# A change to a kernel

A Trainium2 kernel in raw Bass. Each change is traced through the code before it is run; then its result is given, and at the end why.

## The inputs

From the reference program:

~~~python
D_MODEL = 1024
BATCH = 1
SEQ = 512
DEPTH = 1
GRID_W = 64
CTX_LEN = 256
HY_WIDTH = 512
ML_HEADS = 4
ML_DK = 64
ML_DV = 128
ML_WIDTH = ML_HEADS * ML_DV
MIX_WIDTH = HY_WIDTH + ML_WIDTH
HY_COLS = 3 * HY_WIDTH
QK_COLS = ML_HEADS * ML_DK
N_GATES = 4 * ML_HEADS
ML_COLS = 2 * QK_COLS + 2 * ML_WIDTH + N_GATES
IN_COLS = HY_COLS + ML_COLS
SHORT_W = 3
FILTER_EMB = 33
FILTER_HIDDEN = 64
DECAY_TARGET = 1e-2
FAST_DECAY_PCT = 0.3
SLOW_DECAY_PCT = 1.5
CHUNK = 128
GATE_CAP = 15.0
N_EXPERTS = 16
EXPERT_FF = 2048
CAP_FACTOR = 2
EPS = 1e-6
kernel_name = 'hyena_mlstm_ec_moe_diffusion_block'
_drawn_inputs = setup_inputs
def setup_inputs(seed: int = 0) -> dict:
    key = jax.random.key(seed)
    ks = iter(jax.random.split(key, 40))
    def nrm(shape, scale):
        return scale * jax.random.normal(next(ks), shape, jnp.float32)
    D, E, F, H = D_MODEL, N_EXPERTS, EXPERT_FF, ML_HEADS
    f_bias = jnp.linspace(3.0, 6.0, H, dtype=jnp.float32)[None, :]
    ml_gate_b = jnp.concatenate([nrm((DEPTH, H), 0.1), f_bias + nrm((DEPTH, H), 0.1),
                                 nrm((DEPTH, H), 0.1), f_bias + nrm((DEPTH, H), 0.1)], axis=-1)
    return {
        'x': nrm((BATCH, SEQ, D), 1.0),
        'c': nrm((BATCH, D), 1.0),
        'ctx': nrm((BATCH, CTX_LEN, D), 1.0),
        'c_ctx': nrm((D,), 1.0),
        'w_mod': nrm((DEPTH, D, 6 * D), D ** -0.5),
        'b_mod': nrm((DEPTH, 6 * D), 0.01),
        'pre_norm1': 1.0 + nrm((DEPTH, D), 0.05),
        'post_norm1': 1.0 + nrm((DEPTH, D), 0.05),
        'pre_norm2': 1.0 + nrm((DEPTH, D), 0.05),
        'post_norm2': 1.0 + nrm((DEPTH, D), 0.05),
        'w_in': nrm((DEPTH, D, IN_COLS), D ** -0.5),
        'conv_w': nrm((DEPTH, SHORT_W, HY_COLS), SHORT_W ** -0.5),
        'conv_b': nrm((DEPTH, HY_COLS), 0.01),
        'filt_w1': nrm((DEPTH, FILTER_EMB, FILTER_HIDDEN), FILTER_EMB ** -0.5),
        'filt_b1': nrm((DEPTH, FILTER_HIDDEN), 0.1),
        'filt_w2': nrm((DEPTH, FILTER_HIDDEN, FILTER_HIDDEN), FILTER_HIDDEN ** -0.5),
        'filt_b2': nrm((DEPTH, FILTER_HIDDEN), 0.1),
        'filt_w3': nrm((DEPTH, FILTER_HIDDEN, FILTER_HIDDEN), FILTER_HIDDEN ** -0.5),
        'filt_b3': nrm((DEPTH, FILTER_HIDDEN), 0.1),
        'filt_w4': nrm((DEPTH, FILTER_HIDDEN, 2 * HY_WIDTH), 0.02),
        'filt_freq': 1.0 + nrm((DEPTH, FILTER_HIDDEN), 0.05),
        'hyena_bias': nrm((DEPTH, HY_WIDTH), 0.5),
        'ml_gate_b': ml_gate_b,
        'ml_norm': 1.0 + nrm((DEPTH, ML_WIDTH), 0.05),
        'w_out': nrm((DEPTH, MIX_WIDTH, D), MIX_WIDTH ** -0.5),
        'w_router': nrm((DEPTH, D, E), D ** -0.5),
        'w_exp_gate': nrm((DEPTH, E, D, F), D ** -0.5),
        'w_exp_up': nrm((DEPTH, E, D, F), D ** -0.5),
        'w_exp_down': nrm((DEPTH, E, F, D), F ** -0.5),
    }
def setup_inputs(seed=0):
    import zlib
    import numpy as np
    out = dict(_drawn_inputs(seed))
    spreads = {}
    factors = {'post_norm2': 2.71}
    for name, (base, spread) in spreads.items():
        noise = np.random.default_rng([zlib.crc32(name.encode()), seed]).standard_normal(out[name].shape)
        drawn = base * np.exp(spread * noise) if base else spread * noise
        out[name] = jnp.asarray(drawn.astype(out[name].dtype))
    for name, factor in factors.items():
        out[name] = (out[name] * factor).astype(out[name].dtype)
    return out
~~~

## The kernel

This version passes the check below. Parts that the changes do not touch are left out, as marked.

~~~python
import math
from contextlib import ExitStack
import numpy as np
import concourse.bass as bass
from concourse import mybir
F32 = mybir.dt.float32
ALU = mybir.AluOpType
ACT = mybir.ActivationFunctionType
AX = mybir.AxisListType
D, L, LC = 1024, 512, 256
P = 128
KD = D // P
NLT, NCT = L // P, LC // P
# ... lines 14 to 17 left out
E, FF, CAP = 16, 2048, 64
# ... lines 19 to 24 left out
CH = 512
# ... lines 26 to 37 left out
def shape_constants():
# ... lines 39 to 47 left out
    cst[:, C_SUM:C_SUM + E] = i[:, None] % 32 == np.arange(E)[None, :]
# ... lines 49 to 58 left out
    pe = np.concatenate([np.broadcast_to(er[:, None, :], (rows, GRID_W, D // 2)),
                         np.broadcast_to(ec[None, :, :], (rows, GRID_W, D // 2))], axis=-1)
# ... lines 61 to 68 left out
    dl = np.ascontiguousarray(np.broadcast_to(deltas[None, :], (P, HY)).astype(np.float32))
# ... lines 70 to 82 left out
def pair_rows(k):
    return slice(2 * P * (k // 2) + k % 2, 2 * P * (k // 2 + 1), 2)
def block_kernel(nc, A, out):
    ctx = ExitStack()
    with ctx:
# ... lines 88 to 103 left out
        x3 = xl[:, :].rearrange("p (c n) -> p c n", c=NLT)
# ... lines 105 to 107 left out
        aff2 = col[:, 168:184].rearrange("p (w k) -> p w k", w=2)
# ... lines 109 to 113 left out
        slotm = col[:, 204:268].rearrange("p (e c) -> p e c", e=E)
        affr = col[:, 268:332].rearrange("p (e c) -> p e c", e=E)
# ... lines 116 to 190 left out
        mrow = fr[:, 3072:3584]
        gt = moe[:, 3584:4352]
        xst = moe[:, 0:1024].rearrange("p (k n) -> p k n", k=KD)
        sil = moe[:, 1024:2048].rearrange("p (b n) -> p b n", b=2)
        hid = moe[:, 2048:3072].rearrange("p (b n) -> p b n", b=2)
        hdt = moe[:, 3072:4096].rearrange("p (b n) -> p b n", b=2)
        hdl = moe[:, 0:1024].rearrange("p (b n) -> p b n", b=2)
        ye = moe[:, 4096:5120]
        psel = moe[:, 5120:5632].rearrange("p (c n) -> p c n", c=NLT)
        pw = fr[:, 2048:2560].rearrange("p (c n) -> p c n", c=NLT)
# ... lines 201 to 206 stand in the diff
        wra = slot(2, 2304, 2560).rearrange("p (k e) -> p k e", k=KD)
        lgp = slot(2, 0, 512)
        junk = moe[:, 0:1024]
        x1t = yacc[:, :].rearrange("p (k t) -> p k t", k=KD)
        lg = fr[:, 512:576].rearrange("p (c e) -> p c e", c=NLT)
        mx4 = fr[:, 576:580]
        sm4 = fr[:, 580:584]
        rc4 = fr[:, 584:588]
        aft = fr[:, 592:656].rearrange("p (c e) -> p c e", c=NLT)
        wka = fr[:, 1024:1280]
# ... lines 217 to 222 left out
        keep = fr[:, 3216:3216 + NSQ * E]
        mks = fr[:, 3360:3360 + NSQ * E]
        mke = mks.rearrange("p (e n) -> p e n", n=NSQ)
        sums = fr[:, 1792:1792 + NSQ * E]
        rk2 = fr[:, 656:784].rearrange("p (e w c) -> p e w c", e=E, w=2)
# ... lines 228 to 230 left out
        d_taps, d_dft, d_inv, d_fw = map(sem, ["d_taps", "d_dft", "d_inv", "d_fw"])
        d_x, d_pos, d_ctx, d_row, d_gate, d_wr = map(sem, ["d_x", "d_pos", "d_ctx", "d_row", "d_gate", "d_wr"])
        d_home = [sem(f"d_home{i}") for i in range(3)]
        d_w = [sem(f"d_w{i}") for i in range(2)]
        d_ring = [sem(f"d_ring{i}") for i in range(NSLOT)]
        d_out = sem("d_out")
        names = ["p_vt", "p_fil", "p_kf", "p_ksp", "p_w", "p_modt", "p_g1", "p_htl", "p_htc", "p_gt",
                 "p_gtr", "p_dec", "p_lgp", "a_lgp", "p_hy", "p_utr", "p_qk", "p_kc", "p_ktr", "p_v",
                 "p_st", "p_o", "p_usp", "p_inv", "p_sc", "p_mb", "p_num", "p_ytr", "p_y", "p_h2", "p_lg",
                 "p_aft", "p_th", "p_rk", "p_xs", "p_gu", "p_pwt", "p_ht", "p_dn", "p_sca", "v_ch",
# ... lines 241 to 247 stand in the diff
                 "a_pwt", "a_ye", "a_hdt", "a_fsd", "g_ms", "g_zero", "g_kw", "g_sel", "g_cp"]
        S = {n: sem(n) for n in names}
        SLOT_OF = [3, 7, 6, 5, 0, 1, 4, 2]
        NPAIR = E // 2
        TILES = []
        for e2 in range(2):
            for q in range(4):
                TILES += [("g", 4 * e2 + q), ("u", 4 * e2 + q)]
            TILES += [("d", 4 * e2 + q) for q in range(4)]
        NTI = len(TILES)
# ... lines 258 to 260 left out
        FIRST_BANK = [6, 7, 4, 5]
        def ring_turn(i, first):
            return i - sum(n < i for n in OWN_HOME) if first else i - len(OWN_HOME)
# ... lines 264 to 293 left out
        def _(sp):
            def rows(dst, r, src, n):
                sp.dma_start(dst[r:r + n, :], src.rearrange("(a b) -> a b", b=P)).then_inc(d_vec2, 16)
# ... lines 297 to 309 left out
            def weight(n):
# ... lines 311 to 314 left out
                dst = slot(at)
                if kind == "m":
                    r, kp = divmod(i, 4)
                    src = w_mod[kp * 2 * P:(kp + 1) * 2 * P, r * 2048:(r + 1) * 2048]
                    dst = dst.rearrange("p (k n) -> p k n", k=2)
                elif kind == "i":
                    src, dst = w_in[:, i * CH:(i + 1) * CH], dst.rearrange("p (k n) -> p k n", k=KD)
                else:
                    src, dst = w_out[:, i * CH:(i + 1) * CH], dst.rearrange("p (k n) -> p k n", k=KD)
                sp.dma_start(dst, src.rearrange("(k p) n -> p k n", p=P)).then_inc(d_w[at], 16)
# ... lines 325 to 334 left out
            def expert_tile(i, pair, order=TILES):
                kind, st = order[i]
                e2, q = divmod(st, 4)
                first = isinstance(pair, int) and pair == 0
                r = ring_turn(i, first) % NSLOT
                dst, loaded = slot(SLOT_OF[r]), d_ring[r]
                if first and i in OWN_HOME:
                    dst, loaded = OWN_HOME[i], d_home[list(OWN_HOME).index(i)]
                ex = 2 * pair + e2
                if kind == "d":
# ... lines 345 to 350 stand in the diff
                    src = src.rearrange("o (p k) n -> p (o k) n", p=P)
                    dst = dst.rearrange("p (k n) -> p k n", k=2)
                sp.dma_start(dst, src).then_inc(loaded, 16)
            def used(i, pair, order=TILES):
                kind, st = order[i]
                if kind == "d":
                    sp.wait_ge(S["p_dn"], 8 * pair + st + 1)
                else:
                    sp.wait_ge(S["p_gu"], 16 * pair + 2 * st + (1 if kind == "g" else 2))
            for n in range(len(LOADS)):
                if n == 2:
                    sp.dma_start(cx, A["ctx"][0].rearrange("(c p) n -> p c n", p=P)).then_inc(d_ctx, 16)
                    sp.dma_start(x3, A["x"][0].rearrange("(c p) n -> p c n", p=P)).then_inc(d_x, 16)
# ... lines 364 to 383 left out
            sp.dma_start(wr.rearrange("p (a b) e -> p a (b e)", b=2), A["w_router"][0].rearrange("(a p b) e -> p a (b e)", p=P, b=2)).then_inc(d_wr, 16)
            sp.wait_ge(S["p_num"], NH * NLT)
            sp.wait_ge(S["v_hn"], NLT)
            expert_tile(6, 0)
            sp.wait_ge(S["p_w"], len(DONE))
            expert_tile(4, 0)
            expert_tile(5, 0)
            expert_tile(7, 0)
            sp.wait_ge(S["p_lg"], NLT)
            sp.wait_ge(S["p_g1"], 5)
# ... lines 394 to 400 stand in the diff
                if i + NSLOT < NTI - 1:
                    expert_tile(i + NSLOT, 0)
                else:
                    expert_tile(i + NSLOT - (NTI - 1), 1)
            with sp.Fori(1, NPAIR - 1) as j:
                for i in range(NTI):
                    used(i, j)
                    expert_tile((i + NSLOT) % NTI, j if i + NSLOT < NTI else j + 1)
            for i in range(NTI - NSLOT):
                used(i, NPAIR - 1, LAST)
# ... lines 411 to 420 left out
        def _(pool):
# ... lines 422 to 451 left out
            def combination(j, first):
# ... lines 453 to 457 left out
                if not first:
# ... lines 459 to 463 left out
            pool.wait_ge(S["v_slot"], 2)
# ... lines 465 to 470 left out
        def _(pe):
            mm, tr = nc.tensor.matmul, nc.tensor.transpose
# ... lines 473 to 482 left out
            for n in range(3):
# ... lines 484 to 487 left out
                for half in range(2):
# ... lines 489 to 493 left out
                    x = mm(B[2][r, (n % 2) * LC:(n % 2 + 1) * LC], w, src, start=True, stop=True)
# ... lines 495 to 503 left out
            for n, (w, c) in enumerate(TAPS):
# ... lines 505 to 508 left out
                mm(B[b][:, :], fh[r, (c % 2) * P:(c % 2 + 1) * P], fws[r, w, :], start=True, stop=True)\
# ... lines 510 to 517 left out
            def mod_tile(i):
# ... lines 519 to 522 left out
                for k in range(2):
                    for n in range(4):
                        x = mm(B[2][32 * n:32 * n + 32, :], cpad[:, 2 * kp + k, :], w[:, k, n * CH:(n + 1) * CH],
# ... lines 526 to 528 left out
            def mod_row(r):
                pe.wait_ge(S["v_mod"], r * KD)
                take(2)
                for n in range(4):
                    x = mm(B[2][32 * n:32 * n + 32, :], cst[:, C_ONE:C_ONE + 32], racc[:, n * CH:(n + 1) * CH],
# ... lines 534 to 536 left out
            def mod_turn(r, b):
                pe.wait_ge(S["v_mrow"], r + 1)
                take(b)
                for q in range(4):
                    x = tr(B[b][:, q * P:(q + 1) * P], mrow[:, pair_rows(q) if r else slice(q * P, (q + 1) * P)], idn)
                x.then_inc(S["p_modt"], 1)
                users[b] = (S["v_aff"], r + 1)
            def gate_rows(g, n0, b0):
                pe.wait_ge(S["v_grow"], g + 1)
                for h in range(2):
                    take(b0 + h)
                    row = 32 * (n0 + h)
                    mm(B[b0 + h][:, :], ident[:, row:row + 1].to_broadcast([P, P]), (mrow, prow)[g][:, :],
# ... lines 550 to 557 left out
            def spectrum(n, src, p_done, odd_used, even_used, banks):
                kc, w = divmod(n, 2)
                banks[n] = []
                for odd in (1, 0):
                    b = next_bank()
                    for c in (2 * odd, 2 * odd + 1):
                        x = mm(B[b][:, :], dft[:, w, c, kc * P:(kc + 1) * P], src(w, c), start=(c % 2 == 0), stop=(c % 2 == 1))
# ... lines 565 to 597 left out
            for k in range(KD):
                for n in range(3):
                    x = mm(B[0][32 * n:32 * n + 16, 0:LC], wgate_sb[:, k, :], ht[:, k, n * LC:(n + 1) * LC],
# ... lines 601 to 603 left out
            def hyena_tile(i, between=None):
                w = weights("i", i).rearrange("p (k n) -> p k n", k=KD)
                for m in range(NCH):
                    b = next_bank()
                    for k in range(KD):
                        x = mm(B[b][:, :], w[:, k, m * P:(m + 1) * P], ht[:, k, LC:], start=(k == 0), stop=(k == KD - 1))
# ... lines 610 to 629 left out
            mm(B[0][:, 0:24], cst[:, C_UP:C_UP + P], lf[:, 0, :, :], start=True, stop=True)
            mm(B[0][:, 32:56], cst[:, C_LO:C_LO + P], lf[:, 1, :, :], start=True, stop=True)
            mm(B[0][:, 64:88], ones, lf[:, 0, :, :], start=True, stop=True)
            mm(B[0][:, 96:120], ones, lf[:, 1, :, :], start=True, stop=True).then_inc(S["p_dec"], 1)
# ... lines 634 to 643 left out
            mm(B[0][:, 64:128], mrow_t[0:64, 0:1].to_broadcast([64, P]), upper(64),
# ... lines 645 to 647 left out
            for m in range(4):
                b = next_bank()
                for k in range(KD):
                    x = mm(B[b][:, :], w[:, k, m * P:(m + 1) * P], ht[:, k, LC:], start=(k == 0), stop=(k == KD - 1))
# ... lines 652 to 659 left out
            def context_keys(c):
                b = next_bank()
                for k in range(KD):
                    x = mm(B[b][:, 0:QK], ht[:, k, c * P:(c + 1) * P], w[:, k, QK:2 * QK], start=(k == 0), stop=(k == KD - 1))
# ... lines 664 to 687 left out
            def product_spectrum(n):
                usp_bank[n] = []
                for odd in (1, 0):
                    b, c = next_bank(), 2 * (n // 2) + odd
                    mm(B[b][:, :], dft[:, n % 2, c, 0:P], us[:, c, :], start=True, stop=True).then_inc(S["p_usp"], 1)
# ... lines 693 to 699 left out
            def inverse(m):
# ... lines 701 to 705 left out
                for wv in range(2):
                    x = mm(B[b][:, t], folded(c, wv)[:, i * P:(i + 1) * P], idft[:, wv, c, :], start=(wv == 0), stop=(wv == 1))
# ... lines 708 to 712 left out
            for t in range(NTT):
# ... lines 714 to 716 left out
                for k in range(KD):
                    x = mm(B[b][:, :], ht[:, k, t * P:(t + 1) * P], w[:, k, :], start=(k == 0), stop=(k == KD - 1))
# ... lines 719 to 729 left out
            def states(n0, n1):
                for n in range(n0, n1):
# ... lines 732 to 737 left out
                    for h in range(NH):
                        po = DK * (h % 2)
                        x = mm(B[n % 2][po:po + DK, (h // 2) * (DV + 1):(h // 2 + 1) * (DV + 1)],
# ... lines 741 to 743 left out
            def scores(h0):
# ... lines 745 to 747 left out
                for c in range(NLT):
                    for h in heads:
                        po, t = DK * (h % 2), slice(c * P, (c + 1) * P)
                        x = mm(B[SCORE_BANK[h]][:, t], kt[po:po + DK, h // 2, t], qt[po:po + DK, h // 2, t],
# ... lines 752 to 756 left out
            def maxima(h):
                for d in range(2):
                    take(mb_bank(h, d))
                for c in range(NLT):
                    for d in range(2):
                        r, rows = 32 * d + 4 * step_of(d, NCT + c) + h, slice(32 * d, 32 * d + 32)
                        x = mm(B[mb_bank(h, d)][:, c * P:(c + 1) * P], ident[rows, r:r + 1].to_broadcast([32, P]),
# ... lines 764 to 769 left out
            def gate_products(n0, n1):
                for n in range(n0, n1):
# ... lines 772 to 774 left out
                    x = mm(B[O_BANK[c]][:, :], ht[:, k, LC + c * P:LC + (c + 1) * P], wo_in[:, k, :],
# ... lines 776 to 790 left out
            def numerators(n):
# ... lines 792 to 795 left out
                for i, h in enumerate(heads):
# ... lines 797 to 799 left out
                    mm(B[5 + 2 * i][:, 0:2 * (DV + 1)].rearrange("p (d n) -> p d n", d=2),
                       qt[po:po + DK, h // 2, c * P:(c + 1) * P], carried[:, c:8 - c:7 - 2 * c, own], start=True, stop=True)
                for i, h in enumerate(heads):
                    if c == 0:
                        pe.wait_ge(S["v_sw"], 2 * h + 2)
                    for d in range(2):
                        o = d * (DV + 1)
                        x = mm(B[4 + 2 * i][:, o:o + DV + 1], ebufs[h % 2][:, d, c * P:(c + 1) * P], v1[:, NCT + c, h, :],
# ... lines 808 to 810 left out
            def project(c, ks, halves=(0, 1)):
                for half in halves:
                    b = 2 * c + half
                    if ks[0] == 0:
                        take(b)
                    for k in ks:
# ... lines 817 to 819 left out
                        x = mm(B[b][:, :], lhs, wo[half][:, k, :], start=(k == 0), stop=(k == KD - 1))
                    if ks[-1] == KD - 1:
# ... lines 822 to 860 left out
            def rows_turned(c):
                for g in range(2):
# ... lines 863 to 865 left out
                    for k in range(4):
                        x = tr(B[b][:, k * P:(k + 1) * P], x3[:, c, pair_rows(4 * g + k)], idn)
                    x.then_inc(S["p_h2"], 1)
                    by_act = g == (0 if c == NLT - 1 else 1)
                    users[b] = (S["a_h2"] if by_act else S["v_h2"], c + 1)
            def partial_logits(c):
                first = "v_h2" if c < NLT - 1 else "a_h2"
                second = "a_h2" if c < NLT - 1 else "v_h2"
                b = PART_BANK[c]
                take(b)
                for k in range(KD):
                    if k % 4 == 0:
                        pe.wait_ge(S[second if k else first], c + 1)
                    g = 32 * (k % 4)
                    x = mm(B[b][g:g + 32, 128:256], wra[:, k, :], x1t[:, k, c * P:(c + 1) * P], start=(k < 4), stop=(k >= 4))
                x.then_inc(S["p_lgp"], 1)
                users[b] = (S["a_lgp"], c + 1)
            def logits(c):
# ... lines 884 to 886 left out
                mm(B[4 if c < NLT - 1 else 7][:, c * E:(c + 1) * E], lgp[:, c * P:(c + 1) * P], cst[:, C_SUM:C_SUM + E],
                   start=True, stop=True).then_inc(S["p_lg"], 1)
            def keep_busy(b, n):
                take(b)
                for _ in range(n):
                    mm(B[b][:, :], idn, cst[:, 0:CH], start=True, stop=True)
# ... lines 893 to 895 left out
            pe.wait_ge(S["v_wra"], 1)
# ... lines 897 to 902 left out
            project(3, ml_ks, (1,))
            logits(1)
            partial_logits(2)
            pe.wait_ge(S["v_wra"], 2)
            keep_busy(0, 1)
            logits(2)
            take(5)
            mm(B[5][:, 0:E], ones, shs, start=True, stop=True).then_inc(S["p_g1"], 1)
            rows_turned(3)
            partial_logits(3)
# ... lines 913 to 919 stand in the diff
                x = tr(B[6 + c // 2][0:E, (c % 2) * P:(c % 2 + 1) * P], aft[:, c, :], idn)
                if c % 2:
                    x.then_inc(S["p_aft"], 1)
            gate_rows(1, 2, 0)
            keep_busy(2, 7)
            pe.wait_ge(S["v_th"], 1)
            take(1)
            tr(B[1][:, 0:E], thr[0:E, :].to_broadcast([E, P]), upper(E)).then_inc(S["p_th"], 1)
            pe.wait_ge(S["v_mkt"], 1)
            take(0)
            ranks = B[0][:, 0:2 * NLT * E].rearrange("p (e n) -> p e n", e=E)
            mm(ranks, cst[:, C_UP:C_UP + P], mke[:, :, 1:NSQ], start=True, stop=False)
            pe.wait_ge(S["v_mkt"], 2)
            before = sums.rearrange("p (e n) -> p e n", n=NSQ)[:, :, 0:NSQ - 1]
            mm(ranks, ones, before, start=False, stop=True).then_inc(S["p_rk"], 1)
            keep_busy(2, 1)
            pe.wait_ge(S["v_slot"], 2)
            def gather_half(j, g):
                for k in range(4):
                    for c in range(NLT):
                        dk = 4 * g + k
                        x = mm(B[6 + g][:, k * P:(k + 1) * P], x3[:, c, pair_rows(dk)], psel[:, c, :],
                               start=(c == 0), stop=(c == NLT - 1))
                x.then_inc(S["p_xs"], 1)
            def gather_quarter(q, ks=(0, 1)):
                for k in ks:
                    for c in range(NLT):
                        if q == 0 and k == 0:
# ... lines 948 to 954 stand in the diff
                    i = (LAST if last else TILES).index((kind, st))
                    if first and i in OWN_HOME:
                        n = list(OWN_HOME).index(i)
                        pe.wait_ge(d_home[n], 16 * (len(range(n, NROW, 3)) + 1))
                        return OWN_HOME[i]
# ... lines 960 to 965 stand in the diff
                    for c in range(NLT):
                        x = tr(B[4][:, c * P:(c + 1) * P], pw[:, c, :], idn)
                    x.then_inc(S["p_pwt"], 1)
                def gate_up(e2):
                    for q in range(4):
                        if last and e2 == 1 and q == 1:
                            pe.wait_ge(S["v_yacc"], 8 * jm + 8)
                            weights_turned()
                        if last and e2 == 1 and q in (2, 3):
                            accumulator(q - 2)
# ... lines 976 to 992 stand in the diff
                                    rows = slice(CAP, P) if n % 2 else slice(0, CAP)
                                    x = mm(B[2 * up + n // 2][rows, :], xst[:, 2 * q + k, CAP * e2:CAP * (e2 + 1)],
                                           w[:, k, n * CH:(n + 1) * CH],
                                           start=(q == 0 and k == 0), stop=(q == 3 and k == 1))
# ... lines 997 to 1003 stand in the diff
                    b = 3 if m else 4
                    for k in range(4):
                        x = tr(B[b][:, k * P:(k + 1) * P], hid[:, m, k:CH:4], idn)
                    x.then_inc(S["p_ht"], 1)
                def down(e2):
                    turned = S["v_hdt" if e2 else "a_hdt"]
                    src = hdl if last and e2 else hdt
                    own = last and e2 == 1
                    bank = LAST_DOWN if own else 5
                    for q in range(4):
                        if q % 2 == 0:
                            pe.wait_ge(turned, 2 * jm + 2 + q // 2 + 1)
                        if q == 0 and not (first and e2 == 0) and not own:
# ... lines 1017 to 1019 left out
                        for k in range(4):
                            for half in range(2):
                                x = mm(B[bank][CAP * half:CAP * (half + 1), :],
# ... lines 1023 to 1041 left out
                if first:
# ... lines 1043 to 1057 left out
                if not first:
# ... lines 1059 to 1065 left out
            def accumulator(n):
                c, half = divmod(n, 2)
                mm(B[SCATTER_BANK[n]][:, :], idn, y3[:, c, half * CH:(half + 1) * CH], start=True, stop=False)
            def scatter(jm, ns):
                for n in ns:
# ... lines 1071 to 1076 left out
                    mm(B[6 + half][:, :], pwt[:, c, :], ye[:, half * CH:(half + 1) * CH],
# ... lines 1078 to 1083 left out
            for n in range(2 * NLT):
                c, half = divmod(n, 2)
                if n == 1:
                    pe.wait_ge(S["v_ye"], 1)
                if n == 4:
                    accumulator(7)
                mm(B[SCATTER_BANK[n]][:, :], pwt[:, c, :], ye[:, half * CH:(half + 1) * CH],
                   start=False, stop=True).then_inc(S["p_sca"], 1)
        @block.scalar
        def _(act):
# ... lines 1094 to 1097 left out
            for n, name in enumerate(("filt_b1", "filt_b2", "filt_b3", "filt_freq")):
                act.dma_start(vr2[R_FB + n:R_FB + n + 1, :].rearrange("p (h n) -> p h n", h=2),
                              A[name].unsqueeze(1).broadcast_to([1, 2, FH])).then_inc(d_vec2, 16)
# ... lines 1101 to 1115 left out
            def odd_part(n, p_done, dst, banks, used):
                act.wait_ge(p_done, 2 * n + 1)
                a.activation(dst, B[banks[n][0]][:, :], ACT.Copy).then_inc(used, 1)
            def filter_odd(n):
                odd_part(n, S["p_ksp"], ksp[:, n % 2, n // 2, 1, :], ksp_bank, S["a_ksp"])
            def squares(t):
                if t >= NCT:
                    act.wait_ge(S["v_x"], t - NCT + 1)
                src = cx[:, t, :] if t < NCT else x3[:, t - NCT, :]
# ... lines 1125 to 1154 left out
            for m in range(4):
                act.wait_ge(S["p_qk"], m + 1)
                dst = (qt if m < 2 else kt)[:, m % 2, :]
                a.activation(dst, B[qk_bank[m]][:, :], ACT.Copy, scale=DK ** -0.5 if m < 2 else 1.0)\
# ... lines 1159 to 1241 left out
            for c in range(NLT):
# ... lines 1243 to 1255 left out
                    .then_inc(S["a_sdy"], 1)
                if c == NLT - 1:
                    partial_copied(2)
                    x1_half(c, 0)
                act.wait_ge(S["v_x1"], 2 * c + 2)
                link(a.activation(junk, x3[:, c, :], ACT.Square, accum_out=ss2[:, c:c + 1]))
                a.activation(sd2[:, c:c + 1], ss2[:, c:c + 1], ACT.Sqrt, scale=1.0 / D, bias=epsc).then_inc(S["a_ss2"], 1)
                if 1 <= c < 3:
                    x1_half(c - 1, 1)
                if c == 2:
# ... lines 1266 to 1272 stand in the diff
            for h in range(2):
# ... lines 1274 to 1280 stand in the diff
            def expert_pair(j, last):
                def silu(e2):
                    act.wait_ge(S["p_gu"], 16 * j + 8 * e2 + 7)
                    for m in range(2):
                        a.activation(sil[:, m, :], B[m][:, :], ACT.Silu).then_inc(S["a_sil"], 1)
                def weights_turned():
                    act.wait_ge(S["p_pwt"], j + 1)
                    a.activation(pwt, B[4][:, :].rearrange("p (c n) -> p c n", c=NLT), ACT.Copy).then_inc(S["a_pwt"], 1)
                def results(e2):
                    act.wait_ge(S["p_dn"], 8 * j + 4 * e2 + 4)
# ... lines 1291 to 1298 left out
                if last:
                    weights_turned()
                    silu(1)
                    a.activation(sdy[:, 0:1], epsc, ACT.Sqrt)
                    results(0)
                    results(1)
                    return
                results(0)
                silu(1)
                weights_turned()
# ... lines 1309 to 1315 stand in the diff
                                 scale=aff2[:, 0, dk:dk + 1], bias=aff2[:, 1, dk:dk + 1]).then_inc(S["a_xs"], 1)
            with act.Fori(0, NPAIR - 1) as j:
                expert_pair(j, False)
            expert_pair(NPAIR - 1, True)
            for n in range(2 * NLT):
                c, half = divmod(n, 2)
                act.wait_ge(S["v_yacc"], 8 * (NPAIR - 1) + n + 1)
                a.activation(sil[:, half, :], B[SCATTER_BANK[n]][:, :], ACT.Square,
                             accum_out=(sy if half else ss2)[:, c:c + 1]).then_inc(S["a_sy"], 1)
                act.wait_ge(S["a_sy"], 2 * NLT + n + 1)
# ... lines 1326 to 1331 left out
        def _(dve):
# ... lines 1333 to 1344 left out
            for n in range(3):
# ... lines 1346 to 1350 left out
                link(v.tensor_scalar(fa, ft, MAGIC, MAGIC, ALU.add, ALU.subtract))
                v.tensor_tensor(fa, ft, fa, ALU.subtract).then_inc(S["v_arg"], 1)
# ... lines 1353 to 1359 left out
                if n == 1:
                    dve.wait_ge(d_taps, 48)
                    v.tensor_tensor(fws[:, 0, :], fw4[:, 0:HY], fw4[:, HY:2 * HY], ALU.add).then_inc(S["v_fws"], 1)
                    v.tensor_tensor(fws[:, 1, :], fw4[:, 0:HY], fw4[:, HY:2 * HY], ALU.subtract).then_inc(S["v_fws"], 1)
# ... lines 1364 to 1380 left out
            for c in range(NLT):
                v.tensor_tensor(x3[:, c, :], x3[:, c, :], xn[:, c, :], ALU.add).then_inc(S["v_x"], 1)
            def parts(n, p_done, lo, hi, banks, odd_used, used):
# ... lines 1384 to 1387 left out
                v.tensor_tensor(hi, even, hi, ALU.subtract).then_inc(used, 1)
# ... lines 1389 to 1395 left out
            for t in range(NTT):
                src = cx[:, t, :] if t < NCT else x3[:, t - NCT, :]
                dst = cx[:, t, :] if t < NCT else xn[:, t - NCT, :]
                v.tensor_scalar(dst, src, rst[:, t:t + 1], None, ALU.mult).then_inc(S["v_xn"], 1)
# ... lines 1400 to 1446 left out
            def conv(n):
# ... lines 1448 to 1453 left out
                dst = (x0t[:, m, :], ut[:, m, :], ctmp[:, m % 2, :])[i]
                w = [v2t[:, R_CW + 12 * s + n:R_CW + 12 * s + n + 1] for s in range(3)]
                link(v.tensor_scalar(dst, src[:, :], w[1], v2t[:, R_CB + n:R_CB + n + 1], ALU.mult, ALU.add))
                link(stt(dst[:, 1:L], src[:, 0:L - 1], w[0], dst[:, 1:L], ALU.mult, ALU.add))
                x = stt(dst[:, 0:L - 1], src[:, 1:L], w[2], dst[:, 0:L - 1], ALU.mult, ALU.add)
                if i < 2:
                    x.then_inc(S["v_conv"], 1)
                else:
                    link(x)
                    v.tensor_tensor(ut[:, m, :], ut[:, m, :], dst, ALU.mult).then_inc(S["v_conv"], 1)
# ... lines 1464 to 1474 left out
            for d in range(2):
                o = d * NTT * 16
                src = B[1][:, o:o + NTT * 16].rearrange("p (s n) -> p s n", s=NTT)[:, :, 8 * d:8 * d + 8]
                bias = gb[:, 8 * d:8 * d + 8].unsqueeze(1).broadcast_to([P, NTT, 8])
# ... lines 1479 to 1498 left out
            for n in range(7):
                s = 1 << n
                src, dst = atp[:, n % 2, :], atp[:, 1 - n % 2, :]
                link(v.tensor_tensor(dst[0:32, 64:192], src[0:32, 64:192], src[0:32, 64 - s:192 - s], ALU.max))
                link(v.tensor_tensor(dst[32:64, 64:192], src[32:64, 64:192], src[32:64, 64 + s:192 + s], ALU.max))
# ... lines 1504 to 1513 left out
            for s in range(NTT):
                link(v.tensor_tensor(by_dir(mend, s), by_dir(mprev, s), by_dir(B[0][:, 64:128], s), ALU.max))
                if s + 1 < NTT:
                    link(v.tensor_tensor(by_dir(mprev, s + 1), by_dir(mend, s), by_dir(ew[:, 3, :], s), ALU.subtract))
            v.tensor_tensor(mcur, B[0][:, 0:64], mprev, ALU.max).then_inc(S["v_m"], 1)
            dve.wait_ge(S["v_m"], 1)
            link(v.tensor_tensor(ew[:, 0, :], mprev, mcur, ALU.subtract))
            link(v.tensor_tensor(ew[:, 1, :], ew[:, 1, :], mcur, ALU.subtract))
            link(v.tensor_tensor(ew[:, 2, :], aco, mend, ALU.subtract))
            v.tensor_tensor(ew[:, 3, :], mprev, mend, ALU.subtract).then_inc(S["v_ew"], 1)
# ... lines 1524 to 1546 left out
            v.tensor_tensor(two(aff2[:, 1, :]), turned(0, 2, 0), two(v1t[:, R_BMOD + 24:R_BMOD + 32]),
# ... lines 1548 to 1569 left out
            def product_parts(n):
# ... lines 1571 to 1573 left out
                if n < 2:
                    odd = diffs[:, n, :]
                    link(v.tensor_tensor(usp[:, n, 0, :], even, odd, ALU.add))
                    x = v.tensor_tensor(odd, even, odd, ALU.subtract) if n == 0 else \
                        v.tensor_tensor(odd, odd, even, ALU.subtract)
                else:
                    odd = usp[:, n - 2, 1, :]
                    link(v.tensor_tensor(osums[:, n - 2, :], even, odd, ALU.add))
                    x = v.tensor_tensor(odd, even, odd, ALU.subtract)
                x.then_inc(S["v_usp"], 1)
            def two_frequencies():
                dve.wait_ge(S["v_usp"], NLT)
                link(v.tensor_tensor(usp1[:, :, 0, :], diffs, usp[:, ::-1, 1, :], ALU.add))
                link(v.tensor_tensor(usp1[:, :, 1, :], diffs, usp[:, ::-1, 1, :], ALU.subtract))
                link(v.tensor_tensor(usp[:, :, 1, :], usp[:, :, 0, :], osums, ALU.subtract))
                link(v.tensor_tensor(usp[:, :, 0, :], usp[:, :, 0, :], osums, ALU.add))
            def spectra_product(k):
# ... lines 1591 to 1597 left out
                link(v.tensor_tensor(ur, cprod[0], cprod[1], ALU.subtract))
                link(v.tensor_tensor(ui, kr, ki, ALU.add))
                link(v.tensor_tensor(ksp[:, :, k, 0, :], u[:, :, 0, :], u[:, :, 1, :], ALU.add))
                link(v.tensor_tensor(ksp[:, :, k, 1, :], u[:, :, 0, :], u[:, :, 1, :], ALU.subtract))
            def fold():
                link(v.tensor_tensor(usp[:, :, 0, :], ksp[:, :, 0, 0, :], ksp[:, :, 1, 0, :], ALU.add))
                link(v.tensor_tensor(usp[:, :, 1, :], ksp[:, :, 0, 0, :], ksp[:, :, 1, 0, :], ALU.subtract))
                link(v.tensor_tensor(ksp[:, :, 0, 0, :], ksp[:, :, 0, 1, :], ksp[:, ::-1, 1, 1, :], ALU.add))
                v.tensor_tensor(ksp[:, :, 1, 0, :], ksp[:, :, 0, 1, :], ksp[:, ::-1, 1, 1, :], ALU.subtract).then_inc(S["v_cx"], 1)
# ... lines 1607 to 1622 left out
            def weights_of(h):
                for d in range(2):
# ... lines 1625 to 1627 left out
                    for c in range(NLT):
                        r = 32 * d + 4 * step_of(d, NCT + c) + h
                        x = stt(ebufs[h % 2][:, d, c * P:(c + 1) * P], B[mb_bank(h, d)][:, c * P:(c + 1) * P], aco[:, r:r + 1],
                                cst[:, (C_BF, C_BB)[d]:(C_BF, C_BB)[d] + P], ALU.subtract, ALU.max)
# ... lines 1632 to 1646 left out
            def x1_half(c, g):
                dve.wait_ge(S["p_h2"], 2 * c + g + 1)
                v.tensor_copy(x1t[:, 4 * g:4 * g + 4, c * P:(c + 1) * P],
                              B[2 * (c % 2) + g][:, :].rearrange("p (k t) -> p k t", k=4)).then_inc(S["v_h2"], 1)
# ... lines 1651 to 1656 left out
            def head(h):
# ... lines 1658 to 1665 left out
                for d in range(2):
                    rb = dab[:, :, d].unsqueeze(2).broadcast_to([P, NLT, DV])
# ... lines 1668 to 1685 left out
            for c in range(NLT):
                hc = hsum[:, c, :].rearrange("p (h n) -> p h n", h=NH)
                link(v.tensor_tensor(hc, hc, ssq[:, 4 * c:4 * c + 4].unsqueeze(2).broadcast_to([P, NH, DV]), ALU.mult))
                stt(hsum[:, c, :], og[:, c, :], 1.0, hsum[:, c, :], ALU.add, ALU.mult).then_inc(S["v_hn"], 1)
            dve.wait_ge(S["p_modt"], 3)
            link(v.tensor_tensor(two(aff2[:, 0, :]), turned(6, 0, 0), two(v1t[:, R_BMOD + 32:R_BMOD + 40]), ALU.add))
            stt(aff2[:, 0, :], aff2[:, 0, :], 1.0, v1t[:, R_PRE2:R_PRE2 + 8], ALU.add, ALU.mult).then_inc(S["v_aff"], 1)
            gate_row(1)
            def scaled_logits(c):
                dve.wait_ge(S["p_lg"], c + 1)
                return stt(lg[:, c, :], B[4 if c < NLT - 1 else 7][:, c * E:(c + 1) * E], rs2[:, c:c + 1], shs, ALU.mult, ALU.add)
            for c in range(NLT):
# ... lines 1698 to 1702 left out
                for half in range(2):
                    h = slice(half * CH, (half + 1) * CH)
                    stt(x3[:, c, h], ctmp[:, half, :], ry[:, c:c + 1], x3[:, c, h], ALU.mult, ALU.add).then_inc(S["v_x1"], 1)
                if c == NLT - 1:
                    x1_half(c, 1)
                    dve.wait_ge(S["p_g1"], 3)
                    link(v.tensor_copy(shs, B[5][:, 0:E]))
# ... lines 1710 to 1713 left out
                if c == 0:
                    dve.wait_ge(d_wr, 16)
                    link(v.memset(wra[:, :, E:32], 0.0))
                    v.tensor_tensor(wra[:, :, 0:E], wr, aff2[:, 0, :].unsqueeze(2).broadcast_to([P, KD, E]), ALU.mult)\
                        .then_inc(S["v_wra"], 1)
                    link(v.tensor_tensor(shp, wr, aff2[:, 1, :].unsqueeze(2).broadcast_to([P, KD, E]), ALU.mult))
                    v.tensor_reduce(shs, shp.rearrange("p k e -> p e k"), AX.X, ALU.add).then_inc(S["v_wra"], 1)
                if c == 1:
                    link(v.memset(mks, 0.0))
                    link(v.memset(keep, 1.0))
                    link(v.memset(keep.rearrange("p (e n) -> p e n", n=NSQ)[:, :, 0:1], 0.0))
                if 1 <= c < 3:
                    x1_half(c - 1, 0)
                if c == 2:
# ... lines 1728 to 1739 stand in the diff
            link(v.tensor_copy(wkb[0:E, :], B[6][0:E, 0:2 * P]))
            dve.wait_ge(S["a_aft"], 1)
            for r in range(CAP // 8):
                cur, nxt = (wkb, wka) if r % 2 == 0 else (wka, wkb)
                top8 = tops[0:halves, 8 * r:8 * r + 8]
                link(v.max(out=top8, in_=cur[0:halves, :]))
                if r < CAP // 8 - 1:
                    link(v.match_replace(out=nxt[0:halves, :], in_to_replace=top8, in_values=cur[0:halves, :], imm_value=-1.0))
            link(v.tensor_copy(lows[0:E, :], tops[32:32 + E, ::-1]))
            link(v.tensor_tensor(best[0:E, :], tops[0:E, :], lows[0:E, :], ALU.max))
            v.tensor_reduce(thr[0:E, :], best[0:E, :], AX.X, ALU.min).then_inc(S["v_th"], 1)
            dve.wait_ge(S["p_th"], 1)
            least = B[1][:, 0:E].unsqueeze(1).broadcast_to([P, NLT, E])
            tiles_of = mke[:, :, 1:NSQ].rearrange("p e (w c) -> p w c e", w=2)
            v.tensor_tensor(tiles_of[:, 0, :, :], aft, least, ALU.is_gt)
            v.tensor_tensor(tiles_of[:, 1, :, :], aft, least, ALU.is_equal).then_inc(S["v_mkt"], 1)
            dve.wait_ge(S["v_mkt"], 1)
            v.tensor_tensor_scan(sums, keep, mks, 0.0, ALU.mult, ALU.add).then_inc(S["v_mkt"], 1)
            dve.wait_ge(S["p_rk"], 1)
            link(v.tensor_tensor(rk2, B[0][:, 0:2 * NLT * E].rearrange("p (e w c) -> p e w c", e=E, w=2),
                                 mke[:, :, 1:NSQ].rearrange("p e (w c) -> p e w c", w=2), ALU.mult))
            v.tensor_tensor(slotm, rk2[:, :, 0, :], rk2[:, :, 1, :], ALU.add).then_inc(S["v_slot"], 1)
            dve.wait_ge(S["v_slot"], 2)
            def selection(j):
                v.tensor_copy(slp, slotm[:, bass.ds(2 * j, 2), :].rearrange("p e c -> p (e c)")).then_inc(S["v_sel"], 1)
                dve.wait_ge(S["v_sel"], 4 * j + 1)
                for e2 in range(2):
                    io = cst[:, C_IO:C_IO + CAP].unsqueeze(1).broadcast_to([P, NLT, CAP])
                    sl = slp[:, 4 * e2:4 * e2 + 4].unsqueeze(2).broadcast_to([P, NLT, CAP])
                    v.tensor_tensor(peq[:, :, CAP * e2:CAP * e2 + CAP], io, sl, ALU.is_equal).then_inc(S["v_sel"], 1)
                dve.wait_ge(S["v_sel"], 4 * j + 3)
                if isinstance(j, int) and j == 0:
                    v.tensor_copy(slp[:, 0:1], slotm[:, 0, 0:1]).then_inc(S["v_sel"], 1)
                    return
# ... lines 1774 to 1780 stand in the diff
            def scattered(jm, n):
                c, half = divmod(n, 2)
                dve.wait_ge(S["p_sca"], 8 * jm + n + 1)
                dst = y3[:, c, half * CH:(half + 1) * CH]
                v.tensor_tensor(dst, dst, B[6 + half][:, :], ALU.add).then_inc(S["v_yacc"], 1)
            def expert_pair(jm, first, last):
                def hidden(e2, m):
                    if m == 0:
                        dve.wait_ge(S["p_gu"], 16 * jm + 16 + 8 * e2 + 8)
                    dve.wait_ge(S["a_sil"], 4 * jm + 4 + 2 * e2 + m + 1)
                    v.tensor_tensor(hid[:, m, :], sil[:, m, :], B[2 + m][:, :], ALU.mult).then_inc(S["v_hid"], 1)
# ... lines 1792 to 1795 left out
                if not first:
                    scattered(jm, 0)
                hidden(0, 1)
                if not first:
# ... lines 1800 to 1805 left out
                    hidden(1, m)
                turned_hidden(0)
                turned_hidden(1)
                if not last:
                    gathered(jm + 2)
            for c in range(NLT):
                for e2 in range(2):
                    x = stt(psel[:, c, CAP * e2:CAP * e2 + CAP], cst[:, C_IO:C_IO + CAP], slotm[:, e2, c:c + 1],
                            rs2[:, c:c + 1].to_broadcast([P, CAP]), ALU.is_equal, ALU.mult)
                x.then_inc(S["v_slot"], 1)
# ... lines 1816 to 1824 stand in the diff
            dve.wait_ge(S["g_ms"], 2)
            with dve.Fori(0, NPAIR - 2) as jm:
                expert_pair(jm, False, False)
            expert_pair(NPAIR - 2, False, True)
            dve.wait_ge(S["p_dn"], 8 * NPAIR)
            v.tensor_copy(ye[CAP:P, CH:2 * CH], B[LAST_DOWN][CAP:P, :]).then_inc(S["v_ye"], 1)
            def gated(c):
                for half in range(2):
                    n, h = 2 * c + half, slice(half * CH, (half + 1) * CH)
                    dve.wait_ge(S["p_sca"], 8 * (NPAIR - 1) + n + 1)
                    v.tensor_tensor(y3[:, c, h], B[SCATTER_BANK[n]][:, :], g2p[:, h], ALU.mult).then_inc(S["v_yacc"], 1)
            def result(c):
# ... lines 1837 to 1839 left out
                for h in (slice(0, D),) if c < NLT - 1 else (slice(0, CH), slice(CH, D)):
                    stt(y3[:, c, h], y3[:, c, h], ry[:, c:c + 1], x3[:, c, h], ALU.mult, ALU.add).then_inc(S["v_res"], 1)
# ... lines 1842 to 1863 left out
~~~

## The check

Each version is built for the chip and then run in the instruction-level simulator with its race detector on. The run must end, and the outputs must be finite and agree with the reference within bounds. A version can fail by a data race, a semaphore race, a deadlock, NaN or inf, wrong values, a read of memory that it has not written, or a refusal by the build. The simulator fills memory that was never written with NaN and refuses most reads of bytes that still belong to an earlier tile.

## Change 1, to the kernel above

~~~diff
--- before.py
+++ after.py
@@ -201,6 +201,7 @@
         pwt = moe[:, 5632:6144].rearrange("p (c n) -> p c n", c=NLT)
         peq = fr[:, 0:512].rearrange("p (c n) -> p c n", c=NLT)
         y3 = yacc[:, :].rearrange("p (c n) -> p c n", c=NLT)
+        HALVED = 9
         OWN_HOME = {6: moe[:, 1024:5120], 23: yacc[:, :]}
         B = [ctx.enter_context(nc.psum_tensor(f"B{i}", [P, 512], F32)) for i in range(8)]
         wr = slot(2, 2048, 2176).rearrange("p (k e) -> p k e", k=KD)
@@ -241,7 +242,7 @@
                  "v_vt", "v_mod", "v_arg", "v_hpm", "v_kf", "v_mrow", "v_aff", "v_grow", "v_xn", "v_htc", "v_cpad",
                  "v_gsum", "v_sel", "v_x", "v_ew", "v_cs", "v_at", "v_cum", "v_m", "v_mt",
                  "v_conv", "v_ksp", "v_usp", "a_hq", "v_fws", "v_kc", "v_st", "v_cx", "v_inv", "v_d", "v_sw", "v_tot", "v_hs", "v_hn", "v_x1",
-                 "v_wra", "v_h2", "v_ye", "a_aft", "v_sub", "v_aft", "v_th", "v_mkt", "v_slot", "v_xs", "v_hid",
+                 "v_wra", "v_h2", "v_ye", "a_aft", "p_half", "v_aft", "v_th", "v_mkt", "v_slot", "v_xs", "v_hid",
                  "v_hdt", "v_yacc", "v_res", "s_cp", "a_ch", "a_th", "a_fil", "a_dec", "a_ksp", "a_ss",
                  "a_std", "a_htl", "a_gt", "a_lf", "a_ew", "a_us", "a_qk", "a_ktr", "a_v", "a_o", "a_usp",
                  "a_e", "a_n2", "a_sq", "a_yt", "a_sy", "a_sdy", "a_ss2", "a_h2", "a_exp", "a_xs", "a_sil",
@@ -345,6 +346,11 @@
                     src = A["w_exp_down"][0, bass.ds(ex, 1), q * CH:(q + 1) * CH, :]
                     src = src.rearrange("o (p k) n -> p (o k) n", p=P)
                     dst = dst.rearrange("p (k n) -> p k n", k=4)
+                    if first and i == HALVED:
+                        sp.wait_ge(S["p_half"], 1)
+                        sp.dma_start(dst[:, 0:2, :], src[:, 0:2, :]).then_inc(d_wr, 16)
+                        used(0, 0)
+                        src, dst = src[:, 2:4, :], dst[:, 2:4, :]
                 else:
                     w = A["w_exp_gate" if kind == "g" else "w_exp_up"]
                     src = w[0, bass.ds(ex, 1), q * 2 * P:(q + 1) * 2 * P, :]
@@ -394,7 +400,8 @@
             expert_tile(8, 0)
             expert_tile(23, 0)
             for i in range(6):
-                used(i, 0)
+                if i:
+                    used(i, 0)
                 expert_tile(i + NSLOT + 1, 0)
             for i in range(7, NTI - 1):
                 used(i, 0)
@@ -913,7 +920,7 @@
             keep_busy(0, 1)
             logits(3)
             keep_busy(0, 1)
-            pe.wait_ge(S["v_aft"], 1)
+            pe.wait_ge(S["v_aft"], 2)
             take(6)
             take(7)
             for c in range(NLT):
@@ -948,7 +955,7 @@
                             pe.wait_ge(S["v_slot"], 3 + c)
                         x = mm(B[FIRST_BANK[q]][:, k * P:(k + 1) * P], x3[:, c, pair_rows(2 * q + k)], psel[:, c, :],
                                start=(c == 0), stop=(c == NLT - 1))
-                if ks[-1] == 1:
+                if q == 0 or ks[-1] == 1:
                     x.then_inc(S["p_xs"], 1)
             def expert_pair(jm, first, last):
                 def ring_tile(kind, st):
@@ -960,6 +967,8 @@
                     n, r = divmod(ring_turn(i, first), NSLOT)
                     count = NTI // NSLOT * jm + NTI // NSLOT + n + 1
                     pe.wait_ge(d_ring[r], 16 * count)
+                    if first and i == HALVED:
+                        pe.wait_ge(d_wr, 32)
                     return slot(SLOT_OF[r])
                 def weights_turned():
                     pe.wait_ge(S["g_sel"], 2 * jm + 4)
@@ -976,17 +985,20 @@
                         wg = ring_tile("g", 4 * e2 + q).rearrange("p (k n) -> p k n", k=2)
                         if e2 == 0 and first:
                             if q == 0:
-                                gather_quarter(0)
-                                gather_quarter(1, (0,))
+                                gather_quarter(0, (0,))
+                                gather_quarter(0, (1,))
                             elif q < 3:
                                 gather_quarter(q + 1)
-                            pe.wait_ge(S["a_xs" if q % 2 else "v_xs"], 2 * (q // 2) + 2)
+                            pe.wait_ge(S["a_xs" if q % 2 else "v_xs"], 2 * (q // 2) + (2 if q else 1))
                         if e2 == 0 and q == 0 and not first:
                             pe.wait_ge(S["v_xs"], 4 * jm + 8)
                         if e2 == 0 and q == 2 and not first:
                             pe.wait_ge(S["a_xs"], 4 * jm + 8)
                         def products(w, up):
                             for k in range(2):
+                                if first and (e2, q, k, up) == (0, 0, 1, 0):
+                                    x.then_inc(S["p_half"], 1)
+                                    pe.wait_ge(S["v_xs"], 2)
                                 for n in range(4):
                                     if last and e2 == 1 and (q, k, n, up) == (0, 0, 2, 1):
                                         pe.wait_ge(S["a_hdt"], 2 * jm + 4)
@@ -997,7 +1009,7 @@
                             x.then_inc(S["p_gu"], 1)
                         products(wg, 0)
                         if e2 == 0 and first and q == 0:
-                            gather_quarter(1, (1,))
+                            gather_quarter(1)
                         products(ring_tile("u", 4 * e2 + q).rearrange("p (k n) -> p k n", k=2), 1)
                 def turn(e2, m):
                     pe.wait_ge(S["v_hid"], 4 * jm + 4 + 2 * e2 + m + 1)
@@ -1266,7 +1278,7 @@
                     partial_copied(0)
                     x1_half(2, 1)
             partial_copied(3)
-            act.wait_ge(S["v_sub"], 1)
+            act.wait_ge(S["v_aft"], 1)
             a.activation(lg, lg, ACT.Exp).then_inc(S["a_exp"], 1)
             act.wait_ge(S["p_aft"], 2)
             a.activation(wkb[32:32 + E, :], B[7][0:E, 0:2 * P], ACT.Copy).then_inc(S["a_aft"], 1)
@@ -1274,7 +1286,7 @@
                 act.wait_ge(S["p_g1"], h + 4)
                 a.activation(g2p[:, h * CH:(h + 1) * CH], B[h][:, :], ACT.Copy).then_inc(S["s_cp"], 1)
             def gathered(j):
-                act.wait_ge(S["p_xs"], 2 * j + 3)
+                act.wait_ge(S["p_xs"], 2 * j + 4)
                 for k in range(4):
                     a.activation(xst[:, 4 + k, :], B[7][:, k * P:(k + 1) * P], ACT.Identity,
                                  scale=aff2[:, 0, 4 + k:5 + k], bias=aff2[:, 1, 4 + k:5 + k]).then_inc(S["a_xs"], 1)
@@ -1309,7 +1321,7 @@
                 gathered(j + 1)
                 results(1)
             for q in (1, 3):
-                act.wait_ge(S["p_xs"], q + 1)
+                act.wait_ge(S["p_xs"], q + 2)
                 for k in range(2):
                     dk = 2 * q + k
                     a.activation(xst[:, dk, :], B[FIRST_BANK[q]][:, k * P:(k + 1) * P], ACT.Identity,
@@ -1728,12 +1740,12 @@
                     x1_half(2, 0)
             link(scaled_logits(NLT - 1))
             link(v.tensor_reduce(mx4, lg, AX.X, ALU.max))
-            v.tensor_tensor(lg, lg, mx4.unsqueeze(2).broadcast_to([P, NLT, E]), ALU.subtract).then_inc(S["v_sub"], 1)
+            v.tensor_tensor(lg, lg, mx4.unsqueeze(2).broadcast_to([P, NLT, E]), ALU.subtract).then_inc(S["v_aft"], 1)
             dve.wait_ge(S["a_exp"], 1)
             link(v.tensor_reduce(sm4, lg, AX.X, ALU.add))
             link(v.reciprocal(rc4, sm4))
             v.tensor_tensor(aft, lg, rc4.unsqueeze(2).broadcast_to([P, NLT, E]), ALU.mult).then_inc(S["v_aft"], 1)
-            dve.wait_ge(S["v_aft"], 1)
+            dve.wait_ge(S["v_aft"], 2)
             v.tensor_copy(affr, aft.rearrange("p c e -> p e c")).then_inc(S["v_slot"], 1)
             halves = 32 + E
             dve.wait_ge(S["p_aft"], 1)
@@ -1774,7 +1786,7 @@
                 v.tensor_tensor(psel, peq, rs2.unsqueeze(2).broadcast_to([P, NLT, P]), ALU.mult)\
                     .then_inc(S["v_sel"], 1)
             def gathered(j):
-                dve.wait_ge(S["p_xs"], 2 * j + 4)
+                dve.wait_ge(S["p_xs"], 2 * j + 5)
                 for k in range(4):
                     v.tensor_scalar(xst[:, k, :], B[6][:, k * P:(k + 1) * P], aff2[:, 0, k:k + 1], aff2[:, 1, k:k + 1],
                                     ALU.mult, ALU.add).then_inc(S["v_xs"], 1)
@@ -1816,9 +1828,9 @@
             for q in (0, 2):
                 if q == 2:
                     selection(0)
-                dve.wait_ge(S["p_xs"], q + 1)
                 for k in range(2):
                     dk = 2 * q + k
+                    dve.wait_ge(S["p_xs"], q + 2 if q else k + 1)
                     v.tensor_scalar(xst[:, dk, :], B[FIRST_BANK[q]][:, k * P:(k + 1) * P], aff2[:, 0, dk:dk + 1],
                                     aff2[:, 1, dk:dk + 1], ALU.mult, ALU.add).then_inc(S["v_xs"], 1)
             expert_pair(-1, True, False)
~~~

### Trace

1. The diff, in order.
- `HALVED = 9` names one tile.
- Semaphore `v_sub` goes and `p_half` comes.
- `expert_tile` splits the first-pair load of tile 9 into two DMAs, on `d_wr` and `d_ring[0]`, around `used(0, 0)`. The feeding loop skips `used(0, 0)` for i = 0.
- The PE wait on `v_aft` goes from 1 to 2.
- `gather_quarter` increments `p_xs` after each half of quarter 0.
- `ring_tile` adds a wait `d_wr >= 32` for tile 9.
- `gate_up` reorders the gathers. The first wait on `v_xs` becomes 1, and `products` adds the `p_half` increment and a `v_xs` wait of 2. `gather_quarter(1)` is done whole after the gate products.
- ACT waits on `v_aft` 1 instead of `v_sub`.
- The `p_xs` waits in ACT and DVE rise by one, except that DVE's quarter 0 (bank 6) now waits `k + 1` per k.
- DVE's subtract increments `v_aft`, and its own wait becomes 2.

2. Tile indices. TILES for e2 = 0 is g0,u0,g1,u1,g2,u2,g3,u3 (0 to 7), then d0 to d3 (8 to 11). So tile 9 is ("d", 1). `ring_turn(9, True)` = 9 - 1 = 8, since only 6 of OWN_HOME is below 9. With the eight entries of `SLOT_OF`, r = 0 and the slot is `SLOT_OF[0]` = 3. Tile 0 has turn 0, r = 0 and the same slot. The split load therefore overwrites g0.

3. Does the first half overwrite weights still being read? g0 is viewed as k=2 with 2048 columns each, since `w[:, k, n * CH:(n + 1) * CH]` runs n to 3. The down tile is k=4 with 1024 columns each, so `dst[:, 0:2, :]` is columns 0 to 2047, exactly g0's k = 0. `x.then_inc(S["p_half"], 1)` runs at the start of k = 1. At that moment `x` is local to `products` and holds the k = 0, n = 3 matmul, the last reader of those columns. The Trainium skill's TensorE page says matmuls complete in program order, so the increment covers all four. The k = 1 matmuls read columns 2048 to 4095, and those are overwritten only after `used(0, 0)`, which waits for `p_gu >= 1`. The regions are disjoint.

4. Completion counts for tile 9. The second DMA gives `d_ring[0]` its second 16. In `ring_tile`, divmod(8, 8) gives n = 1, and 3·(-1) + 3 + 1 + 1 = 2, so the wait is 32. The first DMA raises `d_wr` from 16 to 32, and PE waits for 32. Could DVE's `dve.wait_ge(d_wr, 16)` be met by the new DMA? That DMA is issued after `p_half`, which follows `v_xs >= 1`, which DVE raises after passing its `d_wr` wait. The two increments are ordered.

5. Does SP lose a wait? For i = 0 `used(0, 0)` now sits inside `expert_tile(9, 0)`, before the second DMA. `p_half` needs only `v_xs` 1 and tile 0, both before anything SP has yet to send. There is no cycle. For later pairs `first` is False, since a loop variable is not an int, so the branch is not built.

6. `v_aft`. DVE increments once at the subtract (1), then again at the multiply (2). ACT's Exp waits for 1. PE's transposes of `aft` and DVE's copy to `affr` wait for 2. One engine makes both increments, and the second follows `a_exp`. The printed lines hold no other wait on `v_aft` or `v_sub`, and omitted ones cannot be judged.

7. `p_xs` counts. Quarter 0 gives 1 (k = 0) and 2 (k = 1), quarter 1 gives 3, quarter 2 gives 4 and quarter 3 gives 5. ACT waits q + 2: 3 for bank 7 and 5 for bank 5. DVE at q = 2 waits 4 for bank 4. The next pair has gather halves 6 and 7 in total. ACT's `gathered(1)` waits 2 + 4 = 6 and DVE's waits 2 + 5 = 7, each the old value plus one for the extra increment. A middle trip, j = 4, gives 12 and 13, again one more than before. The counts agree.

8. `xst` reads. `v_xs` 1 covers `xst[:, 0, :]`, which k = 0 of g0 reads. The inner wait for 2 covers `xst[:, 1, :]` before k = 1. u0 follows on the same queue. g1 waits for `a_xs` 2, and its bank 7 has been filled after g0. For q = 2 the wait is `v_xs` 4, and for q = 3 `a_xs` 4. All the data is present.

9. Who touches bank 6 during quarter 0? `FIRST_BANK[0]` is 6. PE issues `gather_quarter(0, (0,))`: four matmuls into `B[6][:, 0:128]`, the last with `x.then_inc(S["p_xs"], 1)`. Directly after it comes `gather_quarter(0, (1,))`: four matmuls into `B[6][:, 128:256]`. Is there a wait between them? The one in the loop is `pe.wait_ge(S["v_slot"], 3 + c)` under `q == 0 and k == 0`, so k = 1 has none. The wait on `v_xs` comes only after both.

10. The DVE side of that. At q = 0, k = 0 it executes `dve.wait_ge(S["p_xs"], ... k + 1)`, that is 1, and then reads `B[6][:, 0:128]` on all 128 partitions. It is released by the last k = 0 matmul, exactly when PE goes on to the four k = 1 matmuls in the same bank. Nothing orders DVE's read against those writes: `p_xs` 2 is not awaited until k = 1, and PE awaits no `v_xs` before it writes. The old code incremented `p_xs` only when both k of quarter 0 were done, and the following gather went to bank 7.

11. Do different columns save it? The Trainium skill's PSUM page says that a TensorE write and a VectorE read in one bank and quadrant at once raise `PSUM_COLLISION`, disjoint columns included, and that guarding must be by bank and quadrant, not by address. Both accesses span all four quadrants, so there is no quadrant escape. The first k = 1 matmul also has `start=True`, which clears bits but not data, so the values in columns 0 to 127 are unharmed. The fault is the conflict, not the arithmetic.

12. Remaining places. `gather_quarter(1)` writes bank 7 while ACT waits for `p_xs` 3, after both k. Quarters 2 and 3 write banks 4 and 5 with one increment at the end. None of them repeats the overlap. In `products`, `n` and `k` do not shadow anything needed later, and every `x` is bound before use.

13. Weighing. The split load, the renamed semaphore and the shifted counts all close. The halved gather leaves a VectorE read of bank 6 unordered with TensorE writes to bank 6, and the engines reach it together on nearly any schedule, before any expert product. The forecast is a PSUM bank conflict reported as a data race. The remaining doubt is whether the detector looks by bank or by bytes.

Verdict before the run: it fails with a data race (chance of passing: 10 in 100).

### Result

The version failed with a data race.

~~~text
PsumBankConflict: PSUM bank conflict (core 0): DVE READ(B6) and the earlier PE WRITE(B6) both use PSUM bank 6, partitions 0-31, and nothing orders them: the earlier instruction is PE instruction #781 and engine DVE is only synchronized with PE instructions through #777.
Prior Instruction I-1542 :  PE Matmult out=[dt.float32@B6_set+128:[[512, 128], [1, 128]]] in=[dt.float32@moe_set+5504:[[6144, 128], [1, 128]], dt.float32@xl_set+3073:[[4096, 128], [2, 128]]] start_tensor_calc=False stop_tensor_calc=True tile_size=(128, 128) tile_position=(0, 0)  update:S[p_xs]++1
Current Instruction I-3779 : DVE TensorScalarPtr wait:S[p_xs]>=1 out=[dt.float32@moe_set:[[6144, 128], [1, 128]]] in=[dt.float32@B6_set:[[512, 128], [1, 128]], dt.float32@col_set+168:[[620, 128], [1, 1]], dt.float32@col_set+176:[[620, 128], [1, 1]]] op0=AluOpType.mult reverse0=False op1=AluOpType.add reverse1=False apply_transpose=False is_tensor_scalar_addr=False is_scalar_tensor_tensor=False is_tensor_tensor_scan=False negate_second_output=False  update:S[v_xs]++1
~~~

## Trying a fix

Steps 9 to 11 found this fault: I-1542 is a k = 1 gather matmul into B6+128, while I-3779, released by `p_xs` >= 1, reads B6 columns from 0. A separate bank for k = 1 keeps the early first product; waiting for 2 would lose it.

~~~diff
--- before.py
+++ after.py
@@ -954,5 +954,5 @@
                         if q == 0 and k == 0:
                             pe.wait_ge(S["v_slot"], 3 + c)
-                        x = mm(B[FIRST_BANK[q]][:, k * P:(k + 1) * P], x3[:, c, pair_rows(2 * q + k)], psel[:, c, :],
+                        x = mm(B[FIRST_BANK[q or k]][:, k * P:(k + 1) * P], x3[:, c, pair_rows(2 * q + k)], psel[:, c, :],
                                start=(c == 0), stop=(c == NLT - 1))
                 if q == 0 or ks[-1] == 1:
@@ -1832,5 +1832,5 @@
                     dk = 2 * q + k
                     dve.wait_ge(S["p_xs"], q + 2 if q else k + 1)
-                    v.tensor_scalar(xst[:, dk, :], B[FIRST_BANK[q]][:, k * P:(k + 1) * P], aff2[:, 0, dk:dk + 1],
+                    v.tensor_scalar(xst[:, dk, :], B[FIRST_BANK[q or k]][:, k * P:(k + 1) * P], aff2[:, 0, dk:dk + 1],
                                     aff2[:, 1, dk:dk + 1], ALU.mult, ALU.add).then_inc(S["v_xs"], 1)
             expert_pair(-1, True, False)
~~~

`q or k` sends quarter 0's second half to bank 7, where the kernel before the change wrote at this same point, so earlier users are already ordered. DVE reads bank 7 before `v_xs` 2, which PE awaits before `gather_quarter(1)` rewrites that bank. ACT reads it only at `p_xs` 3. All counts stay. The remaining risk is a second fault in the split load or in left-out lines that use the renamed semaphores. Chance of passing: 87 in 100.

The patched version passed the check.

The run confirms that moving quarter 0's k = 1 out of bank 6 clears the conflict in this check; the patched version was not run on a chip. The patch cures the fault and gives up no overlap, since the change already waits for `v_xs` 2 before `gather_quarter(1)`. "Waiting for 2 would lose it" is too strong: `pe.wait_ge(S["v_xs"], 2)` would still follow the first product. No other printed place needs mending.

## Why change 1 failed

The deciding rule is in the message and in the Trainium skill's PSUM page: two engines on one bank and quadrant need an order between them. By that page, colliding reads mostly return wrong data. Before the change, a single `p_xs` increment after both halves of quarter 0 supplied that order. A chip would meet the fault when the two accesses overlap (not run).

The trace in hindsight. The forecast was right, by the right cause. Steps 9 and 10 decided it, and step 11 correctly denied that disjoint columns help.

One reason in step 5 is too narrow: `expert_tile` is also called with the plain integer 1 as its pair, and there `first` is False because the pair is not 0, not because it is a loop variable. The conclusion holds.

The doubt left in step 13, whether the detector goes by bank or bytes, is settled for these two engines: it goes by bank and quadrant. Step 6 rested partly on left-out lines for other users of `v_aft`. The trace named no second fault, and the patched version keeps the split load and the shifted counts.

To carry over. When a PSUM hand-over is split so that the reader starts after the first part, check that the writer's next part goes to another bank or quadrant, or waits for the reader; separate columns of one bank and quadrant do not suffice.
